# A change to a kernel

A Trainium2 kernel in raw Bass. Each change is traced through the code before it is run; then its result is given, and at the end why.

## The inputs

From the reference program:

~~~python
D_MODEL = 1024
BATCH = 1
SEQ = 512
DEPTH = 1
DEC_BATCH = 1
DEC_SEQ = 256
PAST_LEN = 128
D_MIX = D_MODEL
D_ATT = D_MIX // 2
D_CONV = D_MIX - D_ATT
ATT_HEAD_DIM = 64
N_ATT_HEADS = D_ATT // (2 * ATT_HEAD_DIM)
N_MAPS = 2 * N_ATT_HEADS
V_HEAD_DIM = 2 * ATT_HEAD_DIM
CONV_WIDTH = 3
D_IN = 3 * D_ATT + 3 * D_CONV
Q_BLOCK = 128
NUM_BUCKETS = 32
MAX_DISTANCE = 128
N_GROUPS = 4
EXPERTS_PER_GROUP = 4
N_EXPERTS = N_GROUPS * EXPERTS_PER_GROUP
TOP_K_IN_GROUP = 2
D_EXPERT = 256
PLE_DIM = 256
EPS = 1e-6
kernel_name = "hymba_diffattn_shortconv_hmoe_encoder"
_drawn_inputs = setup_inputs
def setup_inputs(seed: int = 0) -> dict:
    key = jax.random.key(seed)
    ks = jax.random.split(key, 26)
    f32 = jnp.float32
    nrm = lambda k, shape, s: jax.random.normal(k, shape, f32) * s
    gain = lambda k, shape: 1.0 + 0.02 * jax.random.normal(k, shape, f32)
    return {
        "x_prompt": nrm(ks[0], (BATCH, SEQ, D_MODEL), 1.0),
        "x_sample": nrm(ks[1], (DEC_BATCH, DEC_SEQ, D_MODEL), 1.0),
        "p_prompt": nrm(ks[2], (DEPTH, BATCH, SEQ, PLE_DIM), 1.0),
        "p_sample": nrm(ks[3], (DEPTH, DEC_BATCH, DEC_SEQ, PLE_DIM), 1.0),
        "norm_mix": gain(ks[4], (DEPTH, D_MODEL)),
        "w_in": nrm(ks[5], (DEPTH, D_MODEL, D_IN), D_MODEL ** -0.5),
        "q_norm": gain(ks[6], (DEPTH, ATT_HEAD_DIM)),
        "k_norm": gain(ks[7], (DEPTH, ATT_HEAD_DIM)),
        "lambda_q1": nrm(ks[8], (DEPTH, ATT_HEAD_DIM), 0.1),
        "lambda_k1": nrm(ks[9], (DEPTH, ATT_HEAD_DIM), 0.1),
        "lambda_q2": nrm(ks[10], (DEPTH, ATT_HEAD_DIM), 0.1),
        "lambda_k2": nrm(ks[11], (DEPTH, ATT_HEAD_DIM), 0.1),
        "attn_sub_norm": gain(ks[12], (DEPTH, V_HEAD_DIM)),
        "conv_w": nrm(ks[13], (DEPTH, CONV_WIDTH, D_CONV), CONV_WIDTH ** -0.5),
        "w_out": nrm(ks[14], (DEPTH, D_MIX, D_MODEL), D_MIX ** -0.5),
        "rel_bias": nrm(ks[15], (NUM_BUCKETS, N_MAPS), 0.1),
        "norm_ffn": gain(ks[16], (DEPTH, D_MODEL)),
        "w_group": nrm(ks[17], (DEPTH, D_MODEL, N_GROUPS), D_MODEL ** -0.5),
        "b_group": nrm(ks[18], (DEPTH, N_GROUPS), 0.01),
        "w_erouter": nrm(ks[19], (DEPTH, D_MODEL, N_EXPERTS), D_MODEL ** -0.5),
        "b_erouter": nrm(ks[20], (DEPTH, N_EXPERTS), 0.01),
        "w_gate_up": nrm(ks[21], (DEPTH, N_EXPERTS, D_MODEL, 2 * D_EXPERT), D_MODEL ** -0.5),
        "w_down": nrm(ks[22], (DEPTH, N_EXPERTS, D_EXPERT, D_MODEL), D_EXPERT ** -0.5),
        "w_ple_proj": nrm(ks[23], (DEPTH, PLE_DIM, D_MODEL), PLE_DIM ** -0.5),
        "w_ple_gate": nrm(ks[24], (DEPTH, D_MODEL, D_MODEL), D_MODEL ** -0.5),
        "ple_norm": gain(ks[25], (DEPTH, D_MODEL)),
    }
def setup_inputs(seed=0):
    import zlib
    import numpy as np
    out = dict(_drawn_inputs(seed))
    spreads = {}
    factors = {'q_norm': 3.594,
     'k_norm': 2.901,
     'lambda_k1': 8.0,
     'lambda_q2': 8.0,
     'attn_sub_norm': 4.706,
     'norm_ffn': 2.847,
     'b_group': 6.245,
     'b_erouter': 5.25,
     'ple_norm': 7.369}
    for name, (base, spread) in spreads.items():
        noise = np.random.default_rng([zlib.crc32(name.encode()), seed]).standard_normal(out[name].shape)
        drawn = base * np.exp(spread * noise) if base else spread * noise
        out[name] = __import__('jax').numpy.asarray(drawn.astype(out[name].dtype))
    for name, factor in factors.items():
        out[name] = (out[name] * factor).astype(out[name].dtype)
    return out
~~~

## The kernel

This version passes the check below. Parts that the changes do not touch are left out, as marked.

~~~python
from contextlib import ExitStack
import numpy as np
import concourse.bass as bass
from concourse import mybir
F32 = mybir.dt.float32
F32R = mybir.dt.float32r
F16 = mybir.dt.float16
I32 = mybir.dt.int32
U32 = mybir.dt.uint32
ALU = mybir.AluOpType
ACT = mybir.ActivationFunctionType
AX_X = mybir.AxisListType.X
P = 128
D = 1024
KD = D // P
SEQS = (512, 256)
TOK = sum(SEQS)
TILES = TOK // P
PROMPT_TILES = SEQS[0] // P
D_ATT = 512
HEADS = 4
MAPS = 2 * HEADS
HD = 64
VD = 128
# ... lines 25 to 33 left out
N = 512
# ... lines 35 to 42 left out
MOE_ORDER = list(range(E))
CONV_B, X_B, GATE_B, Q_B, K_B, V_B = range(6)
# ... lines 45 to 48 left out
WS = 8
RS = 6
GW = 896
REL = 1024
# ... lines 53 to 79 left out
def build(nc, x, xT, pT, w_in, w_out, w_ple, w_moe, w_gate, w_route, gains, cols, rows, rel_bias,
          consts, counts, hot, late, zeros, y_prompt, y_sample):
    bias_dram = nc.dram_tensor("bias_table", (MAPS, REL), F32, kind="Internal").ap()
# ... lines 83 to 86 left out
    with ctx:
# ... lines 88 to 94 left out
        def sb(name, shape, dt, region, off=0):
            return nc.alloc_sbuf_tensor_at(name, shape, dt, offset=at[region] + off)
# ... lines 97 to 102 left out
        W = sb("w_split", [P, WS, 2, 2, N], F32R, "W")
        RAW = sb("w_raw", [P, RS, 2, N], F32, "RAW")
        hTp = sb("h_T_prompt", [P, 2, KD, SEQS[0]], F32R, "A")
        hTs = sb("h_T_sample", [P, 2, KD, SEQS[1]], F32R, "A", 32768)
        xTr = [sb(f"x_T{j}", [P, 2, TOK], F32, r, o_) for j, (r, o_) in enumerate(
            (("R2", 0), ("R2", 6144), ("R4", 0), ("R4", 6144)))]
        xrow = [sb(f"x_row{i}", [P, D], F32, r, o_) for i, (r, o_) in enumerate(
# ... lines 110 to 122 stand in the diff
        toep = [sb("toep0", [P, 2, GW], F32, "X")] + [
            sb(f"toep{h}", [P, 2, GW], F32, "A", 7168 * (h - 1)) for h in range(1, HEADS)]
        mixA = [[sb(f"mix_att{i}_{j}", [P, HEADS, P], F32R, "A", 32768 + 4096 * i + 2048 * j)
                 for j in range(2)] for i in range(2)]
        conv_hi = [sb(f"mix_conv_hi{i}", [P, 4, P], F32R, "A", 40960 + 2048 * i) for i in range(2)]
        conv_lo = [sb(f"mix_conv_lo{i}", [P, 4, P], F32R, "R3", 4096 * i + 2048) for i in range(TILES)]
        ojunk = sb("o_junk", [P, VD], F32, "A", 31744)
        gain2 = sb("gain_ffn", [P, D], F32, "A", 45056)
        aT = [sb(f"a_T{i}", [P, N], F32, "A", 21504 + 2048 * i) for i in range(2)]
        o_tok = [sb(f"o_tok{i}", [P, N], F32, "A", 25600 + 2048 * i) for i in range(3)]
        s_sb = [[sb(f"s{i}_{m}", [P, N], F32, "TMP", 4096 * i + 2048 * m) for m in range(2)]
                for i in range(2)]
        xr = sb("x_again", [P, D], F32, "RAW")
        x2Ts = [sb("x2_T", [P, KD, P], F32, "RAW", 4096)] * (TILES - 1) + [
# ... lines 137 to 143 left out
        p_hots, q_hots = (sb(n, [P, 6, P], F16, "R1", 1536 * i)
                          for i, n in enumerate(("pair_rank_hot", "over_rank_hot")))
# ... lines 146 to 153 left out
        room = [sb(f"w_raw_room{i}", [P, 2, N], F32, "R3", 4096 * i) for i in range(6)]
# ... lines 155 to 158 left out
        xT_first = [sb(f"moe_xT_first{i}", [P, KD, P], F32R, "R3", 16384 + 4096 * i) for i in range(2)]
# ... lines 160 to 162 left out
        actT = [sb(f"moe_actT{i}", [P, 2, P], F32R, "R1", 1024 * i) for i in range(2)]
# ... lines 164 to 223 left out
        colv = sm("colv", 32)
# ... lines 225 to 233 left out
        x_rstd, x_veps = sm("x_rstd", TILES), sm("x_veps", TILES)
# ... lines 235 to 245 left out
        bank = [ctx.enter_context(nc.psum_tensor(f"bank{i}", [P, N], F32)) for i in range(8)]
# ... lines 247 to 259 left out
        a_xq, g_xr = sem("act_x_square"), sem("pool_x_rstd")
        pe_t = sem("pe_transposed")
        t_free = [sem(f"t_bank_free{i}") for i in range(4)]
        pe_acc = sem("pe_projected")
        acc_free = [sem(f"acc_bank_free{i}") for i in range(3)]
# ... lines 265 to 268 left out
        pe_b, a_b, b_st = sem("pe_bias"), sem("act_bias"), sem("bias_stored")
# ... lines 270 to 274 left out
        d_on, pe_ot, a_mix, d_mix, a_mixc, d_mixc = (sem(n) for n in (
# ... lines 276 to 313 left out
        ident = cst[:, C_ID:C_ID + P]
        def tk(i):
            return slice(i * P, (i + 1) * P)
        def f(t):
            return t.bitcast(F32)
        def slot_free(eng, u):
# ... lines 320 to 322 left out
            if v0 < OUT0:
# ... lines 324 to 326 left out
                else:
                    eng.wait_ge(pe_acc, TILES * (b + 1))
# ... lines 329 to 363 left out
        def moe_raw(unit):
# ... lines 365 to 367 left out
            if t % 3 == 1:
                src, loaded, first = raw(MOE0 + j)
# ... lines 370 to 373 left out
        def moe_hi(unit, sets=None):
            src, loaded, n = moe_raw(unit)
# ... lines 376 to 380 left out
            nc.scalar.activation(W[:, WSLOT[unit], 0], src, ACT.Copy).then_inc(hi_done, 1)
# ... lines 382 to 388 left out
        def split_hi(u):
            src, loaded, n = raw(u)
            nc.scalar.wait_ge(loaded, 16 * n)
            nc.scalar.activation(W[:, u % WS, 0], src, ACT.Copy).then_inc(hi_done, 1)
        def split_lo(u):
            nc.vector.wait_ge(hi_done, u + 1)
            nc.vector.tensor_tensor(W[:, u % WS, 1], raw(u)[0], f(W[:, u % WS, 0]),
                                    ALU.subtract).then_inc(lo_done, 1)
        def three(out, hi, lo, whi, wlo, first, last):
            nc.tensor.matmul(out, hi, whi, start=first, stop=False)
            nc.tensor.matmul(out, lo, whi, start=False, stop=False)
            return nc.tensor.matmul(out, hi, wlo, start=False, stop=last)
        def parts(i):
# ... lines 402 to 408 stand in the diff
            (h, i) for i in range(2, TILES) for h in range(HEADS)]
        NI = len(ITEMS)
        VP = PROMPT_TILES
# ... lines 412 to 427 left out
        def _(sp):
            def unit(src, u):
                dst, loaded, _ = raw(u)
                if u >= RS:
                    sp.wait_ge(lo_done, u - RS + 1)
                sp.dma_start(dst, src).then_inc(loaded, 16)
            def x_row(i):
                if i >= 3:
                    sp.wait_ge(a_xq, i - 2)
                elif i == 2:
                    sp.wait_ge(a_xh, 4)
                sp.dma_start(xrow[i % 3][:], x[tk(i)]).then_inc(xrow_ld[i % 3], 16)
            def toeplitz(h):
                src = bass.AP(bias_dram.tensor, 2 * h * REL + 1,
                              [[1, P], [REL, 2], [1, GW]])
                sp.dma_start(toep[h][:], src).then_inc(toep_ld[h], 16)
# ... lines 444 to 452 left out
            for u in range(4, PLE0):
# ... lines 454 to 457 left out
                if u == 8:
                    sp.wait_ge(a_b, 2)
                    sp.dma_start(bias_dram, bias_sb[:]).then_inc(b_st, 16)
                if u == 20:
                    sp.dma_start(cl[:], late).then_inc(late_ld, 16)
                    for j in range(2):
                        sp.dma_start(y_dram[j * TOK:j * TOK + P], zeros).then_inc(late_ld, 16)
                    sp.wait_ge(b_st, 16)
                    sp.wait_ge(a_xq, TILES)
                    toeplitz(0)
            sp.wait_ge(pe_acc, TILES * V_B + VP)
            for h in range(1, HEADS):
                toeplitz(h)
            sp.wait_ge(pe_acc, 36)
            sp.dma_start(gain2[:], gains[1]).then_inc(gain2_ld, 16)
            def x_again(i):
# ... lines 474 to 477 left out
                sp.dma_start(xr[:], x[tk(i)]).then_inc(xr_ld, 16)
            def store_h2(i):
                if i < TILES - 1:
                    sp.wait_ge(d_h2, 2 * i + 2)
                    sp.dma_start(h2_dram[tk(i)], h2[i % 2][:]).then_inc(h_st[i % 2], 16)
                    return
                for half in range(2):
                    c = slice(half * N, (half + 1) * N)
                    sp.wait_ge(a_x2, TILES + 2 + half)
                    sp.dma_start(h2_dram[tk(i), c], h2_last[:, c]).then_inc(h_st[i % 2], 16)
# ... lines 488 to 492 left out
            def store_x2(i):
                sp.dma_start(x2_dram[tk(i)], x2[i][:]).then_inc(x2_st, 16)
            def moe_unit(unit):
                t, j = unit
                dst, loaded, _ = moe_raw(unit)
                if t > LAST:
                    src = w_gate[j]
                else:
                    src = w_moe[MOE_ORDER[t - 1], j]
# ... lines 502 to 504 left out
                sp.dma_start(dst, src).then_inc(loaded, 16)
# ... lines 506 to 537 left out
            def set_unit(src, j):
                sp.dma_start(RAW[:, (MOE0 + j) % RS], src[j]).then_inc(lp_ld[j], 16)
            n = sp.value_load(trips[0:1, 0:1], min_val=1, max_val=OVER_TILES + 1)
            src = expert(0)
# ... lines 542 to 549 left out
            with sp.Fori(0, n) as i:
                src = expert(i + 1)
# ... lines 552 to 554 left out
                src = expert(i)
# ... lines 556 to 573 left out
            def x2_again(i):
                sp.wait_ge(lo_done, MOE0 + AT[(LAST - 1 if i < 4 else LAST), i] + 1)
                sp.dma_start(x2[i][:], x2_dram[tk(i)]).then_inc(room_ld[i], 16)
# ... lines 577 to 606 left out
            for i in range(TILES):
# ... lines 608 to 613 left out
                dst = y_prompt[tk(i)] if i < PROMPT_TILES else y_sample[tk(i - PROMPT_TILES)]
# ... lines 615 to 620 left out
        def _(pool):
# ... lines 622 to 624 left out
            def inv_root(ss, n, e):
                steps[0] += 1
                pool.tensor_scalar(ss, ss, e, None, ALU.add).then_inc(g_sum, 1)
                pool.wait_ge(g_sum, steps[0])
                return pool.tensor_tensor(ss, ss, mhalf[:, 0:n], ALU.pow)
            pool.wait_ge(a_xq, TILES)
            pool.tensor_scalar(x_veps[:], x_rstd[:], EPS, EPS, ALU.add, ALU.mult).then_inc(g_xr, 1)
            inv_root(x_rstd[:], TILES, EPS).then_inc(g_xr, 1)
# ... lines 633 to 653 left out
            pool.tensor_scalar(x2_part[:], x2_part[:], EPS, None, ALU.add).then_inc(g_sum, 1)
            pool.wait_ge(g_sum, steps[0] - 1)
            pool.wait_ge(a_x2, TILES + 1)
            last = x2_ssq[:, TILES - 1:TILES]
            pool.tensor_tensor(last, last, x2_part[:], ALU.add).then_inc(g_sum, 1)
            pool.wait_ge(g_sum, steps[0])
            pool.tensor_tensor(last, last, mhalf[:, 0:1], ALU.pow).then_inc(g_x2, 1)
            def fetch(buf, rows_, loaded):
                pool.indirect_dma_start(buf[:], None, h2_dram,
                                        bass.IndirectOffsetOnAxis(ap=rows_, axis=0),
                                        bounds_check=TOK - 1, oob_is_err=False).then_inc(loaded, 16)
# ... lines 665 to 725 left out
        def _(act):
            act.dma_start(colv[:, 0:15 + 2 * KD], cols).then_inc(gain_ld, 16)
            def x_hi(k):
# ... lines 729 to 732 left out
                act.activation(hTp[:, 0, k], xTr[k // 2][:, k % 2, 0:SEQS[0]], ACT.Copy,
                               scale=colv[:, 23 + k:24 + k]).then_inc(a_xh, 1)
            def x_hi_sample(k):
                act.activation(hTs[:, 0, k], xTr[k // 2][:, k % 2, SEQS[0]:TOK], ACT.Copy,
                               scale=colv[:, 23 + k:24 + k]).then_inc(a_xh, 1)
            def x_square(i):
                act.wait_ge(xrow_ld[i % 3], 16 * (i // 3 + 1 + (i % 3 > 0)))
                act.activation(xrow[i % 3][:], xrow[i % 3][:], ACT.Square, scale=D ** -0.5,
                               accum_out=x_rstd[:, i:i + 1]).then_inc(a_xq, 1)
# ... lines 742 to 748 left out
            act.activation(W[:, 0, 0, 0], RAW[:, 0, 0], ACT.Copy).then_inc(a_xh, 1)
# ... lines 750 to 752 left out
            act.activation(W[:, 0, 0, 1], RAW[:, 0, 1], ACT.Copy).then_inc(hi_done, 1)
# ... lines 754 to 774 left out
            act.wait_ge(g_xr, 2)
            def exps(w):
                nk = keys(ITEMS[w][1])[1]
                for m in range(2):
                    act.wait_ge(d_s, 2 * w + m + 1)
                    s = s_sb[w % 2][m][:, 0:nk]
                    act.activation(s, s, ACT.Exp, bias=mn[:, 2 * w + m:2 * w + m + 1], scale=-1.0,
                                   accum_out=Z[:, 2 * w + m:2 * w + m + 1]).then_inc(a_e, 1)
# ... lines 783 to 787 left out
            def v_out(i):
                n = TILES * V_B + i
                act.wait_ge(pe_acc, n + 1)
                act.activation(v[:, i], bank[n % 3][:], ACT.Copy,
                               scale=x_rstd[:, i:i + 1]).then_inc(acc_free[n % 3], 1)
            for b in range(6):
                for i in range(TILES if b < V_B else VP):
# ... lines 795 to 813 stand in the diff
                        if r >= 1:
                            act.wait_ge(d_ss, r)
                        act.activation(sq_tmp[:], bank[n % 3][:], ACT.Square).then_inc(a_sq, 1)
# ... lines 817 to 827 stand in the diff
                    next_unit(b, i)
                if b == CONV_B:
                    for half in range(2):
                        act.wait_ge(pe_b, half + 1)
                        act.activation(bias_sb[:, half * N:(half + 1) * N], bank[6 + half][0:MAPS],
                                       ACT.Copy, scale=-1.0).then_inc(a_b, 1)
                    act.wait_ge(dch, 4)
                    act.activation(lam[:, 0:2], lam[:, 0:2], ACT.Exp).then_inc(a_lam, 1)
            def evac_aT(w):
# ... lines 837 to 840 left out
                act.activation(aT[w % 2][:, 0:nk], bank[7][:, 0:nk], ACT.Copy).then_inc(a_at, 1)
            def o_out(w):
                h, i = ITEMS[w]
                o_, z = bank[0][:, 0:VD], rz[:, 2 * w:2 * w + 1]
# ... lines 845 to 848 left out
                act.activation(o_tok[i % 3][:, h * VD:(h + 1) * VD], o_, ACT.Copy, scale=z).then_inc(a_o, 1)
                if w >= 1:
                    act.wait_ge(a_o, 2 * w)
                act.activation(ojunk[:], o_, ACT.Square, scale=z,
                               accum_out=o_ssq[:, c:c + 1]).then_inc(a_o, 1)
            def mix_hi(i):
# ... lines 855 to 857 left out
                act.activation(mixA[i % 2][0][:], bank[7][:].rearrange("p (k t) -> p k t", k=4),
                               ACT.Copy, scale=gs[:]).then_inc(a_mix, 1)
            def split_conv_hi(i):
                if i >= 2:
                    act.wait_ge(pe_wo, 2 * (i - 2) + 2)
                act.activation(conv_hi[i % 2][:], gc[i][:], ACT.Copy).then_inc(a_mixc, 1)
            def x2_stats(i):
                ss = x2_ssq[:, i:i + 1]
                act.wait_ge(d_x2, 2 * i + 2)
                if i == 0:
                    act.wait_ge(lo_done, PLE0)
                elif i >= 2:
                    act.wait_ge(h_st[i % 2], 16 * (i // 2))
                act.activation(h2[i % 2][:], x2[i][:], ACT.Square, scale=D ** -0.5,
                               accum_out=ss).then_inc(a_x2, 1)
            def x2T_out(i, half, b=7):
                act.wait_ge(pe_h2, 2 * i + half + 1)
                if i == 0:
                    act.wait_ge(lo_done, PLE0)
                elif half == 0:
# ... lines 878 to 884 stand in the diff
                for half in range(2):
                    if w - 1 - half in H2_AT:
# ... lines 887 to 890 left out
                    slot_free(act, LATE_UNITS[w])
                    split_hi(LATE_UNITS[w])
# ... lines 893 to 898 stand in the diff
                    split_conv_hi(0)
                if w in SPLIT_AT:
# ... lines 901 to 903 left out
            def first_hi(j):
# ... lines 905 to 907 left out
                act.activation(W[:, WSLOT[1, j], 0], first_raw[j][:], ACT.Copy).then_inc(lp_hi, 1)
            def last_stats(half):
                c = slice(half * N, (half + 1) * N)
# ... lines 911 to 922 left out
            act.activation(pTs[0][:], p_raw[:], ACT.Copy).then_inc(a_p, 1)
# ... lines 924 to 931 left out
            for half in range(2):
                c = slice(half * N, (half + 1) * N)
                act.wait_ge(d_h2, 2 * (TILES - 1) + half + 1)
                act.activation(h2_last[:, c], h2_last[:, c], ACT.Copy,
                               scale=x2_ssq[:, TILES - 1:TILES]).then_inc(a_x2, 1)
            def ple_out(i):
                for half in range(2):
                    act.wait_ge(pe_ple, 2 * i + half + 1)
                    act.activation(ple[i][:, half * N:(half + 1) * N], bank[PLE_BANK[i][half]][:],
                                   ACT.Copy).then_inc(a_ple, 1)
# ... lines 942 to 970 left out
            def y_out(t):
# ... lines 972 to 975 left out
                for half in range(2):
                    act.wait_ge(pe_y, 2 * t - 1 + half)
                    act.activation(yb[t % 2][:, half], bank[4 + half][:], ACT.Copy).then_inc(a_y, 1)
            def loop_hi(i, j):
                act.wait_ge(lp_ld[j], i * 16 + 16)
                act.activation(W[:, WSLOT[1, j], 0], RAW[:, (MOE0 + j) % RS], ACT.Copy).then_inc(lp_hi, 1)
# ... lines 982 to 990 left out
            with act.Fori(0, n) as i:
# ... lines 992 to 997 left out
                act.activation(act32[:], bank[3][:, 0:DE].rearrange("p (k t) -> p k t", k=2),
                               ACT.Copy).then_inc(lp_aat, 1)
                loop_hi(i, 3)
                act.wait_ge(lp_free, i + 1)
                for half in range(2):
                    act.wait_ge(lp_y, i * 2 + (half + 1))
                    act.activation(yb[0][:, half], bank[4 + half][:], ACT.Copy).then_inc(lp_ay, 1)
# ... lines 1005 to 1015 left out
            act.activation(act_first[:], bank[3][:, 0:DE].rearrange("p (k t) -> p k t", k=2),
                           ACT.Copy).then_inc(a_aT2, 1)
# ... lines 1018 to 1044 left out
            def x3T_hi(i, halves=(0, 1)):
                for half in halves:
                    act.wait_ge(pe_x3, 2 * i + half + 1)
                    act.activation(x3T[i % 2][0][:, 4 * half:4 * half + 4], bank[6 + half][:].rearrange(
                        "p (k t) -> p k t", k=4), ACT.Copy).then_inc(a_x3, 1)
            act.wait_ge(pe_late, 1)
            act.activation(late_hotT[:], bank[7][:, 0:2 * P].rearrange("p (e t) -> p e t", e=2),
                           ACT.Copy).then_inc(a_late, 1)
# ... lines 1053 to 1068 left out
            for i in range(TILES):
                if i + 1 < TILES:
                    x3T_hi(i + 1)
                for q, (b, c0, c1) in enumerate(PIECES[i]):
                    act.wait_ge(pe_g, 2 * i + q + 1)
                    if i >= 1:
                        act.wait_ge(d_out, 2 * (i - 1) + c0 // N + 1)
                    act.activation(sig[:, c0:c1], bank[b][:, 0:c1 - c0], ACT.Sigmoid).then_inc(a_g2, 1)
        @block.vector
        def _(dve):
            steps = [0]
            def link(ins):
                steps[0] += 1
                ins.then_inc(dch, 1)
                dve.wait_ge(dch, steps[0])
# ... lines 1084 to 1114 left out
            for j in range(2):
                ins = dve.tensor_tensor_reduce(lamv[:, 2 * j * HD:(2 * j + 1) * HD],
                                               lamv[:, 2 * j * HD:(2 * j + 1) * HD],
                                               lamv[:, (2 * j + 1) * HD:(2 * j + 2) * HD], 1.0, 0.0,
                                               ALU.mult, ALU.add, lam[:, j:j + 1])
                link(ins)
            link(dve.tensor_scalar(gs[:], colv[:, 2:3], (1.0 - LAMBDA_INIT) * VD ** 0.5, None, ALU.mult))
            link(dve.tensor_tensor(wr[:], wr[:], colv[:, 15:15 + KD].unsqueeze(2).broadcast_to(
# ... lines 1123 to 1134 stand in the diff
                if b == Q_B:
                    ins = dve.tensor_scalar(qT[i][:], tbank(m), colv[:, 0:1], -HD ** -0.5,
                                            ALU.mult, ALU.mult)
                else:
                    ins = dve.tensor_scalar(kT[:, :, tk(i)], tbank(m), colv[:, 1:2], None, ALU.mult)
                ins.then_inc(t_free[m % 4], 1)
            def scores(w):
                h, i = ITEMS[w]
                nk = keys(i)[1]
                qt = i if i < PROMPT_TILES else i - PROMPT_TILES
# ... lines 1145 to 1149 left out
                for m in range(2):
                    dve.wait_ge(pe_s, 2 * w + m + 1)
                    dve.tensor_tensor_reduce(s_sb[w % 2][m][:, 0:nk],
                                             bank[3 + 2 * (w % 2) + m][:, 0:nk],
                                             toep[h][:, m, c0:c0 + nk], 1.0, 3.0e38,
                                             ALU.add, ALU.min,
                                             mn[:, 2 * w + m:2 * w + m + 1]).then_inc(d_s, 1)
            def combine(w):
# ... lines 1158 to 1162 left out
                                              op0=ALU.mult, op1=ALU.mult))
                s0, s1 = (s_sb[w % 2][m][:, 0:nk] for m in range(2))
                dve.scalar_tensor_tensor(out=s0, in0=s1, scalar=ratio[:, w:w + 1], in1=s0,
                                         op0=ALU.mult, op1=ALU.add).then_inc(d_a, 1)
            def split_conv_lo(i):
                dve.wait_ge(a_mixc, i + 1)
                dve.tensor_tensor(conv_lo[i][:], gc[i][:], f(conv_hi[i % 2][:]),
                                  ALU.subtract).then_inc(d_mixc, 1)
            for b in range(6):
# ... lines 1172 to 1188 stand in the diff
                        dve.reduce_sum(ss, sq_tmp[:].rearrange("p (m d) -> p m d", m=MAPS),
                                       AX_X).then_inc(d_ss, 1)
                        if i >= 1:
                            qk_out(b, i - 1)
                        dve.wait_ge(a_sd, r + 1)
# ... lines 1194 to 1207 stand in the diff
                        scores(0)
                    elif b == V_B and i == 3:
# ... lines 1210 to 1231 stand in the diff
                    link(dve.tensor_scalar(lam[:, 2:3], lam[:, 2:3], LAMBDA_INIT, None, ALU.subtract))
            def o_norm(i):
                ot = o_tok[i % 3][:].rearrange("p (h d) -> p h d", h=HEADS)
                rs = o_ssq[:, HEADS * i:HEADS * (i + 1)]
                dve.wait_ge(g_os, i + 1)
                dve.tensor_tensor(ot, ot, rs.unsqueeze(2).broadcast_to([P, HEADS, VD]),
# ... lines 1238 to 1244 left out
            def x2_sum(i, half):
# ... lines 1246 to 1248 left out
                dve.tensor_tensor(x2[i][:, c], bank[1 + half][:], xr[:, c], ALU.add).then_inc(d_x2, 1)
# ... lines 1250 to 1277 left out
            def tile_hots(i):
# ... lines 1279 to 1292 left out
                dve.tensor_tensor(t_rank_hot[:], bc(cl[:, L_IOTA:L_IOTA + P].unsqueeze(1), [2, P]),
                                  bc(t_md[:].unsqueeze(2), [2, P]), ALU.is_equal).then_inc(d_hot, 1)
# ... lines 1295 to 1300 left out
            def top(i, part):
# ... lines 1302 to 1317 left out
                else:
                    best(r_O[:, 1, i], r_lem[:], r_m2[:, i:i + 1])
                    dve.tensor_tensor(r_M[:, i], r_O[:, 0, i], r_O[:, 1, i], ALU.add).then_inc(d_m, 1)
# ... lines 1321 to 1392 left out
            dve.tensor_tensor(p_hots[:], bc(cl[:, L_IOTA:L_IOTA + P].unsqueeze(1), [6, P]),
                              bc(p_rk[:].unsqueeze(2), [6, P]), ALU.is_equal).then_inc(d_hot, 1)
# ... lines 1395 to 1403 left out
            dve.tensor_tensor(src_u[:, main], val_f[:, main], sec_f[:, main], ALU.add).then_inc(d_tab, 1)
# ... lines 1405 to 1476 left out
            dve.tensor_tensor(src_u[:, over], val_f[:, over], sec_f[:, over], ALU.add).then_inc(d_tab, 1)
# ... lines 1478 to 1534 left out
            def x3_first(half):
# ... lines 1536 to 1538 left out
                h_ = slice(half * N, (half + 1) * N)
                link(dve.scalar_tensor_tensor(out=ga[1][:, h_], in0=ga[1][:, h_], scalar=wgt[:, 0:1],
                                              in1=x2[0][:, h_], op0=ALU.mult, op1=ALU.add))
                dve.scalar_tensor_tensor(out=ga[1][:, h_], in0=gb[1][:, h_],
                                         scalar=wgt[:, TILES:TILES + 1], in1=ga[1][:, h_],
                                         op0=ALU.mult, op1=ALU.add).then_inc(d_x3, 1)
            def x3(q):
# ... lines 1546 to 1548 left out
                for half in range(2):
                    h_ = slice(half * N, (half + 1) * N)
# ... lines 1551 to 1583 left out
            for i in range(TILES):
# ... lines 1585 to 1590 left out
                for q, (_, c0, c1) in enumerate(PIECES[i]):
                    c = slice(c0, c1)
                    dve.wait_ge(a_g2, 2 * i + q + 1)
                    if i >= 1:
                        dve.wait_ge(o_st[c0 // N], 16 * i)
# ... lines 1596 to 1598 left out
                    dve.tensor_tensor(outb[:, c], outb[:, c], x2[i][:, c],
                                      ALU.add).then_inc(d_out, 1)
# ... lines 1601 to 1605 left out
        def _(pe):
            def turn(out, src, k, inc, first=0):
                for q in range(k):
                    ins = pe.transpose(out[:, q * P:(q + 1) * P], src[:, (first + q) * P:(first + q + 1) * P],
                                       ident)
                ins.then_inc(inc, 1)
            def turn_back(out, src, inc):
                for q in range(4):
                    ins = pe.matmul(out[:, q * P:(q + 1) * P], src[:, q * P:(q + 1) * P],
                                    cst[:, C_J:C_J + P], start=True, stop=True)
                ins.then_inc(inc, 1)
# ... lines 1617 to 1624 stand in the diff
                k0, nk = keys(i)
                if w >= 2:
                    pe.wait_ge(d_s, 2 * (w - 1))
                for c in range(0, nk, 256):
                    for m in range(2):
                        r = slice(m * HD, (m + 1) * HD)
# ... lines 1631 to 1651 left out
            def out_part(i, half, ks, hi, lo):
                for k in ks:
# ... lines 1654 to 1661 left out
                    elif i == TILES - 1 and k % 2:
                        ins.then_inc(w_used, 1)
            def conv_part(i, half, ks=range(4)):
# ... lines 1665 to 1667 left out
                out_part(i, half, ks, conv_hi[i % 2], conv_lo[i])
            def att_part(i, half, ks=range(4, KD)):
                pe.wait_ge(d_mix, i + 1)
                out_part(i, half, ks, *mixA[i % 2])
            pe.wait_ge(dch, 2)
            for _ in range(10):
# ... lines 1674 to 1684 stand in the diff
                        if i == k == 0:
                            continue
                        if i == 0:
                            pe.wait_ge(d_xl, 2 * k + 2)
                            if k > 0:
# ... lines 1690 to 1699 stand in the diff
                        ins.then_inc(w_used, 1)
            pe.wait_ge(c_ld, 16 * 7)
            for half in range(2):
                pe.matmul(bank[6 + half][0:MAPS], relb[0:BUCKETS, :], hot_sb[:, half * N:(half + 1) * N],
                          start=True, stop=True).then_inc(pe_b, 1)
            def project(b, i, ks):
                n = TILES * b + i
                if ks[0] == 0 and n >= 3:
                    pe.wait_ge(acc_free[n % 3], n // 3)
                h_, q = parts(i)
                for k in ks:
                    u = 4 * b + k // 2
# ... lines 1712 to 1719 stand in the diff
                        ins.then_inc(w_used, 1)
            for b in range(1, 6):
# ... lines 1722 to 1731 stand in the diff
                            turn_back(out, src, pe_t)
                        else:
                            turn(out, src, 4, pe_t)
                    if b == V_B and i % 2:
                        if i == 1:
                            for m in range(TJ[Q_B] + 2, TJ[K_B] + TILES):
                                t_ready(pe, m)
# ... lines 1739 to 1771 left out
            for n in range(TILES * V_B + 1, TILES * V_B + VP):
                pe.wait_ge(acc_free[n % 3], n // 3 + 1)
            for w in range(1, NI + 1):
                if w == 5:
                    for n in range(34, 36):
                        pe.wait_ge(acc_free[n % 3], n // 3 + 1)
# ... lines 1778 to 1889 left out
            def raw_down(half, a, done):
# ... lines 1891 to 1893 left out
                ins.then_inc(done, 1)
# ... lines 1895 to 2006 left out
def kernel(**inputs):
# ... lines 2008 to 2017 left out
    conv = a["conv_w"][0].reshape(3, 4, P).transpose(2, 0, 1).reshape(P, 12)
    cst, hot, late = constants()
    data = {
        "x": x,
        "xT": x.T.reshape(4, 2, P, TOK).transpose(0, 2, 1, 3),
        "pT": p.T.reshape(2, P, TOK).transpose(1, 0, 2),
        "w_in": units(w_in),
        "w_out": units(np.roll(a["w_out"][0], D_ATT, axis=0)),
# ... lines 2026 to 2059 left out
~~~

## The check

Each version is built for the chip and then run in the instruction-level simulator with its race detector on. The run must end, and the outputs must be finite and agree with the reference within bounds. A version can fail by a data race, a semaphore race, a deadlock, NaN or inf, wrong values, a read of memory that it has not written, or a refusal by the build. The simulator fills memory that was never written with NaN and refuses most reads of bytes that still belong to an earlier tile. The race detector takes semaphore waits and drains, with what follows from them, as order. Queue order serves between TensorE's matmuls and transposes, except in the row-tile case below; on another engine it does not order a compute instruction's write after an earlier compute instruction's read, whatever the distance. It also counts as data races, when nothing orders them, two engines on one PSUM bank and 32-partition quadrant, reads included; two matmuls from different row tiles of one tiling mode into one bank and quadrant; and two Pool instructions in which different Q7 cores both read or both write the same 16 partitions, the cores being counted from each operand's start partition. A wait on an engine's compute instruction covers its earlier compute instructions. Most reads of SBUF or PSUM bytes last written under another tensor's name are refused, padding included.

## Change 1, to the kernel above

~~~diff
--- before.py
+++ after.py
@@ -110,13 +110,18 @@
             (("X", 3072), ("R3", 8192), ("TMP", 0)))]
         tok_tmp = [sb(f"tok_tmp{i}", [P, N], F32, "TMP", 2048 * i) for i in range(2)]
         sq_tmp = sb("sq_tmp", [P, N], F32, "TMP", 4096)
-        u_tok = sb("u_tok", [P, TILES, N], F32, "R1")
+        cT = sb("c_T", [P, 4, TOK], F32, "R1")
         uT = sb("u_T", [P, 4, TOK], F32, "R2")
         convT = sb("conv_T", [P, 4, TOK], F32, "R1")
         kT = sb("k_T", [P, HEADS, TOK], F32, "R2")
         v = sb("v_tok", [P, TILES, N], F32, "R1")
         qT = [sb(f"q_T{i}", [P, HEADS, P], F32, "R3", 4096 * i) for i in range(TILES)]
         gc = [sb(f"conv_out{i}", [P, 4, P], F32, "R3", 4096 * i + 2048) for i in range(TILES)]
+        gcs = sb("conv_outs", [P, TILES, 2, 4, P], F32, "R3")
+        rs = [sb("row_scale_prompt", [P, SEQS[0]], F32, "R4"),
+              sb("row_scale_sample", [P, SEQS[1]], F32, "R4", 4096)]
+        rs2 = [sb("row_scale2_prompt", [P, SEQS[0]], F32, "R4", 8192),
+               sb("row_scale2_sample", [P, SEQS[1]], F32, "R4", 5120)]
         x2 = [sb(f"x2_{i}", [P, D], F32, "R3", 4096 * i) for i in range(TILES)]
         hot_sb = sb("hot_sb", [BUCKETS, REL], F32, "R3")
         bias_sb = sb("bias_sb", [MAPS, REL], F32, "R3", 4096)
@@ -402,7 +407,23 @@
             return (hTp, i) if i < PROMPT_TILES else (hTs, i - PROMPT_TILES)
         def t_ready(eng, m):
             eng.wait_ge(t_free[m % 4], m // 4 + 1)
-        TJ = {X_B: 0, GATE_B: 6, Q_B: 12, K_B: 18}
+        TJ = {Q_B: 0, K_B: 6}
+        def span(i):
+            return ((slice(i, i + 1), slice(0, SEQS[0]), 0) if i < 4 else
+                    (slice(2 * i - 8, 2 * i - 6), slice(SEQS[0], TOK), 1))
+        def across(out, i, k, w, first, last):
+            for c in range(*span(i)[0].indices(4)):
+                if i < 4:
+                    o_, xh, xl = out[:], hTp[:, 0, k], hTp[:, 1, k]
+                else:
+                    o_, xh, xl = (out[:, (c % 2) * SEQS[1]:(c % 2 + 1) * SEQS[1]], hTs[:, 0, k],
+                                  hTs[:, 1, k])
+                once = i < 4 or c % 2 == 0
+                done = i < 4 or c % 2 == 1
+                nc.tensor.matmul(o_, w[:, 0, k % 2, tk(c)], xh, start=first and once, stop=False)
+                nc.tensor.matmul(o_, w[:, 0, k % 2, tk(c)], xl, start=False, stop=False)
+                ins = nc.tensor.matmul(o_, w[:, 1, k % 2, tk(c)], xh, start=False, stop=last and done)
+            return ins
         def keys(i):
             return (0, SEQS[0]) if i < PROMPT_TILES else (SEQS[0], SEQS[1])
         ITEMS = [(0, 0), (0, 1), (1, 0), (2, 0), (3, 0), (1, 1), (2, 1), (3, 1)] + [
@@ -795,19 +816,14 @@
                     n = TILES * b + i
                     if b == CONV_B:
                         act.wait_ge(pe_acc, n + 1)
-                        act.activation(u_tok[:, i], bank[n][:], ACT.Copy,
-                                       scale=x_rstd[:, i:i + 1]).then_inc(acc_free[n % 3], 1)
-                    elif b == X_B:
-                        m = TJ[b] + i
-                        act.wait_ge(pe_t, m + 1)
-                        act.activation(uT[:, :, tk(i)], bank[3 + m % 4][:].rearrange(
-                            "p (k t) -> p k t", k=4), ACT.Copy).then_inc(t_free[m % 4], 1)
-                    elif b == GATE_B:
-                        act.wait_ge(pe_acc, n + 1)
-                        if i >= 2:
-                            act.wait_ge(pe_t, TJ[b] + i - 1)
-                        act.activation(tok_tmp[i % 2][:], bank[n % 3][:], ACT.Copy,
-                                       scale=x_rstd[:, i:i + 1]).then_inc(acc_free[n % 3], 1)
+                        cs, ts, sample = span(i)
+                        act.activation(cT[:, cs, ts], bank[n][:].rearrange("p (c t) -> p c t", c=1 + sample),
+                                       ACT.Copy).then_inc(acc_free[n % 3], 1)
+                    elif b == X_B and i == 1:
+                        act.wait_ge(pe_b, 3)
+                        for func, dst in ((ACT.Square, rs2), (ACT.Copy, rs)):
+                            for q in range(2):
+                                act.activation(dst[q][:], bank[3 + q][:, 0:SEQS[q]], func).then_inc(a_b, 1)
                     elif b in (Q_B, K_B):
                         r = n - TILES * Q_B
                         act.wait_ge(pe_acc, n + 1)
@@ -817,11 +833,11 @@
                         act.wait_ge(d_ss, r + 1)
                         act.activation(qk_ss[:, 8 * r:8 * r + 8], qk_ss[:, 8 * r:8 * r + 8], ACT.Sqrt,
                                        bias=x_veps[:, i:i + 1], scale=1.0 / HD).then_inc(a_sd, 1)
-                    else:
+                    elif b == V_B:
                         if i == 0:
                             table(ACT.Exp, 1)
-                            for m in range(TJ[GATE_B] + 2, TJ[GATE_B] + TILES):
-                                t_ready(act, m)
+                            for j in range(3):
+                                act.wait_ge(acc_free[j], 2 * GATE_B + 2)
                         v_out(i)
                         if i == 2:
                             exps(0)
@@ -878,7 +894,6 @@
                     act.wait_ge(pe_r, i)
                 act.activation(x2Ts[i][:, 4 * half:4 * half + 4], bank[b][:].rearrange(
                     "p (k t) -> p k t", k=4), ACT.Copy).then_inc(a_h2, 1)
-            exps(1)
             for w in range(1, NI + 1):
                 if w - 1 in O_AT:
                     mix_hi(O_AT[w - 1])
@@ -893,6 +908,8 @@
                 if 2 <= w < NI:
                     exps(w)
                 evac_aT(w - 1)
+                if w == 1:
+                    exps(1)
                 if w == 4:
                     v_out(4)
                     v_out(5)
@@ -1123,12 +1140,44 @@
                 [P, KD, ROUTES]), ALU.mult))
             def tbank(m):
                 return bank[3 + m % 4][:].rearrange("p (k t) -> p k t", k=4)
-            def gate_mul(i):
-                m = TJ[GATE_B] + i
-                dve.wait_ge(pe_t, m + 1)
+            def conv(i, n):
+                cs, ts, sample = span(i)
+                c_ = cT[:, cs, ts]
+                wide = [1 + sample, SEQS[sample]]
+                if i == 0:
+                    dve.wait_ge(a_b, 6)
+                dve.wait_ge(acc_free[i % 3], i // 3 + 1)
+                link(dve.tensor_tensor(c_, c_, rs2[sample][:].unsqueeze(1).broadcast_to([P] + wide), ALU.mult))
+                dve.wait_ge(pe_acc, n + 1)
+                dve.tensor_tensor(uT[:, cs, ts], bank[n % 3][:].rearrange("p (c t) -> p c t", c=1 + sample),
+                                  c_, ALU.mult).then_inc(acc_free[n % 3], 1)
+                dve.wait_ge(acc_free[n % 3], n // 3 + 1)
+                s0, e0 = ts.start, ts.stop
+                for c in range(*cs.indices(4)):
+                    link(dve.tensor_scalar(convT[:, c, ts], uT[:, c, ts], colv[:, 3 + 4 + c:4 + 4 + c],
+                                           None, ALU.mult))
+                    for tap, dst, src in ((0, (s0 + 1, e0), (s0, e0 - 1)),
+                                          (2, (s0, e0 - 1), (s0 + 1, e0))):
+                        link(dve.scalar_tensor_tensor(
+                            out=convT[:, c, dst[0]:dst[1]], in0=uT[:, c, src[0]:src[1]],
+                            scalar=colv[:, 3 + 4 * tap + c:4 + 4 * tap + c],
+                            in1=convT[:, c, dst[0]:dst[1]], op0=ALU.mult, op1=ALU.add))
+                link(dve.tensor_tensor(convT[:, cs, ts], convT[:, cs, ts],
+                                       rs[sample][:].unsqueeze(1).broadcast_to([P] + wide), ALU.mult))
+            def gate_mul(i, n):
+                cs, ts, sample = span(i)
+                dve.wait_ge(pe_acc, n + 1)
                 if i == 0:
                     dve.wait_ge(b_st, 16)
-                dve.tensor_tensor(gc[i][:], tbank(m), convT[:, :, tk(i)], ALU.mult).then_inc(t_free[m % 4], 1)
+                if sample:
+                    out = gcs[:, 4:6, 1, cs].rearrange("p t c n -> p c t n")
+                    a, b_ = (bank[n % 3][:].rearrange("p (c t n) -> p c t n", c=2, t=2),
+                             convT[:, cs, ts].rearrange("p c (t n) -> p c t n", t=2))
+                else:
+                    out = gcs[:, 0:4, 1, i]
+                    a, b_ = (bank[n % 3][:].rearrange("p (t n) -> p t n", t=4),
+                             convT[:, i, ts].rearrange("p (t n) -> p t n", t=4))
+                dve.tensor_tensor(out, a, b_, ALU.mult).then_inc(acc_free[n % 3], 1)
             def qk_out(b, i):
                 m = TJ[b] + i
                 dve.wait_ge(pe_t, m + 1)
@@ -1172,17 +1221,14 @@
                 for i in range(TILES if b < V_B else VP):
                     n = TILES * b + i
                     if b == X_B:
-                        if i == 0:
-                            dve.wait_ge(g_xr, 2)
-                        dve.wait_ge(pe_acc, n + 1)
-                        dve.scalar_tensor_tensor(out=u_tok[:, i], in0=bank[n % 3][:],
-                                                 scalar=x_rstd[:, i:i + 1], in1=u_tok[:, i],
-                                                 op0=ALU.mult, op1=ALU.mult).then_inc(acc_free[n % 3], 1)
+                        conv(i, n)
+                    elif b == GATE_B:
+                        gate_mul(i, n)
                     elif b in (Q_B, K_B):
                         r = n - TILES * Q_B
                         ss = qk_ss[:, 8 * r:8 * r + 8]
                         if r == 0:
-                            gate_mul(TILES - 1)
+                            dve.wait_ge(a_xq, TILES)
                         elif i == 0:
                             qk_out(Q_B, TILES - 1)
                         dve.wait_ge(a_sq, r + 1)
@@ -1194,14 +1240,10 @@
                         link(dve.reciprocal(ss, ss))
                         if r >= 2:
                             dve.wait_ge(pe_t, TJ[Q_B] + r - 1)
-                        else:
-                            dve.wait_ge(pe_t, TJ[GATE_B] + 5 + r)
                         dve.tensor_tensor(tok_tmp[i % 2][:].rearrange("p (m d) -> p m d", m=MAPS),
                                           bank[n % 3][:].rearrange("p (m d) -> p m d", m=MAPS),
                                           ss.unsqueeze(2).broadcast_to([P, MAPS, HD]),
                                           ALU.mult).then_inc(acc_free[n % 3], 1)
-                    elif b == GATE_B and i >= 1:
-                        gate_mul(i - 1)
                     elif b == V_B and i == 0:
                         qk_out(K_B, TILES - 1)
                     elif b == V_B and i == 2:
@@ -1210,22 +1252,6 @@
                         combine(0)
                     if b > CONV_B and i < 4:
                         split_lo(4 * (b + 1) + i)
-                if b == X_B:
-                    for m in range(TJ[X_B] + 2, TJ[X_B] + 6):
-                        t_ready(dve, m)
-                    for c in range(4):
-                        link(dve.tensor_scalar(convT[:, c], uT[:, c], colv[:, 3 + 4 + c:4 + 4 + c],
-                                               None, ALU.mult))
-                        s0 = 0
-                        for s in SEQS:
-                            e0 = s0 + s
-                            for tap, dst, src in ((0, (s0 + 1, e0), (s0, e0 - 1)),
-                                                  (2, (s0, e0 - 1), (s0 + 1, e0))):
-                                link(dve.scalar_tensor_tensor(
-                                    out=convT[:, c, dst[0]:dst[1]], in0=uT[:, c, src[0]:src[1]],
-                                    scalar=colv[:, 3 + 4 * tap + c:4 + 4 * tap + c],
-                                    in1=convT[:, c, dst[0]:dst[1]], op0=ALU.mult, op1=ALU.add))
-                            s0 = e0
                 if b == CONV_B:
                     dve.wait_ge(a_lam, 1)
                     link(dve.tensor_tensor(lam[:, 2:3], lam[:, 1:2], lam[:, 0:1], ALU.subtract))
@@ -1617,8 +1643,8 @@
             def t_bank(m):
                 if m >= 4:
                     pe.wait_ge(t_free[m % 4], m // 4)
-                elif m == 3:
-                    pe.wait_ge(a_b, 2)
+                elif m == 0:
+                    pe.wait_ge(a_b, 6)
                 return bank[3 + m % 4]
             def scores(w):
                 h, i = ITEMS[w]
@@ -1674,11 +1700,11 @@
                 pe.matmul(bank[7][:], warm[:, 0:P], warm[:, P:5 * P], start=True, stop=True)
             w = W[:, 0]
             pe.wait_ge(a_xh, 2)
-            pe.matmul(bank[0][:], hTp[:, 0, 0, tk(0)], w[:, 0, 0], start=True, stop=False)
+            pe.matmul(bank[0][:], w[:, 0, 0, tk(0)], hTp[:, 0, 0], start=True, stop=False)
             pe.wait_ge(d_xl, 1)
-            pe.matmul(bank[0][:], hTp[:, 1, 0, tk(0)], w[:, 0, 0], start=False, stop=False)
+            pe.matmul(bank[0][:], w[:, 0, 0, tk(0)], hTp[:, 1, 0], start=False, stop=False)
             pe.wait_ge(d_xl, 2)
-            pe.matmul(bank[0][:], hTp[:, 0, 0, tk(0)], w[:, 1, 0], start=False, stop=False)
+            pe.matmul(bank[0][:], w[:, 1, 0, tk(0)], hTp[:, 0, 0], start=False, stop=False)
             for u, i, ks in ([(0, i, (k,)) for k in range(2) for i in range(TILES)]
                              + [(u, i, (2 * u, 2 * u + 1)) for u in range(1, 4) for i in range(TILES)]):
                     for k in ks:
@@ -1690,10 +1716,7 @@
                                 pe.wait_ge(lo_done, u + 1)
                         elif i == PROMPT_TILES:
                             pe.wait_ge(d_xl, 2 * k + 3)
-                        w = W[:, u]
-                        h_, q = parts(i)
-                        ins = three(bank[i][:], h_[:, 0, k, tk(q)], h_[:, 1, k, tk(q)],
-                                    w[:, 0, k % 2], w[:, 1, k % 2], k == 0, k == KD - 1)
+                        ins = across(bank[i], i, k, W[:, u], k == 0, k == KD - 1)
                     if u == 3:
                         ins.then_inc(pe_acc, 1)
                     elif i == TILES - 1 and k % 2:
@@ -1712,8 +1735,11 @@
                     if i == 0 and k % 2 == 0:
                         pe.wait_ge(lo_done, u + 1)
                     w = W[:, u % WS]
-                    ins = three(bank[n % 3][:], h_[:, 0, k, tk(q)], h_[:, 1, k, tk(q)],
-                                w[:, 0, k % 2], w[:, 1, k % 2], k == 0, k == KD - 1)
+                    if b in (X_B, GATE_B):
+                        ins = across(bank[n % 3], i, k, w, k == 0, k == KD - 1)
+                    else:
+                        ins = three(bank[n % 3][:], h_[:, 0, k, tk(q)], h_[:, 1, k, tk(q)],
+                                    w[:, 0, k % 2], w[:, 1, k % 2], k == 0, k == KD - 1)
                     if k == KD - 1:
                         ins.then_inc(pe_acc, 1)
                     elif i == TILES - 1 and k % 2:
@@ -1722,10 +1748,19 @@
                 for i in range(TILES if b < V_B else VP):
                     n = TILES * b + i
                     project(b, i, range(KD))
+                    if n == TILES * X_B:
+                        pe.wait_ge(g_xr, 2)
+                        pe.wait_ge(acc_free[0], 2)
+                        pe.wait_ge(acc_free[1], 2)
+                        for t in range(TILES):
+                            ins = pe.matmul(bank[3 + t // PROMPT_TILES][:, tk(t % PROMPT_TILES)],
+                                            x_rstd[:, t:t + 1].broadcast_to([P, P]), ident,
+                                            start=True, stop=True)
+                        ins.then_inc(pe_b, 1)
                     pb, pi = divmod(n - 1, TILES)
                     if n >= 1 and pb in TJ:
                         m = TJ[pb] + pi
-                        src = u_tok[:, pi] if pb == X_B else tok_tmp[pi % 2]
+                        src = tok_tmp[pi % 2]
                         out = t_bank(m)
                         pe.wait_ge(acc_free[(n - 1) % 3], (n - 1) // 3 + 1)
                         if pb == Q_B:
~~~

### Trace

1. Hunks in order.
- H1: `u_tok` becomes `cT` [P,4,768] in R1, the offset of `convT` and `v`. New `gcs` [P,6,2,4,128] at R3+0; `rs` at R4+0, R4+4096; `rs2` at R4+8192, R4+5120.
- H2: `TJ` is now Q_B:0, K_B:6; new `span`, `across` (weights stationary, h moving).
- H3: ACT copies `bank[n]` into `cT` for CONV_B; at X_B, i=1 fills `rs2`, `rs` from banks 3, 4; four increments of `a_b`.
- H4: V_B, i=0 waits `acc_free[j] >= 6`.
- H5, H6: `exps(1)` moves behind `evac_aT(0)`.
- H7: DVE `conv(i, n)`; `gate_mul` writes through `gcs`.
- H8: calls them; at r=0 waits `a_xq >= 6`; wait `g_xr` removed.
- H9, H10: old transpose waits and old conv block removed.
- H11: `t_bank(0)` waits `a_b >= 6`.
- H12 to H14: operands swapped, `across` used.
- H15: six broadcast matmuls into banks 3, 4; `pe_b` reaches 3.

2. `span` and `across`. i=0..3 gives chunk i, tokens 0:512, one [128,512] output. i=4 gives chunks 0:2, i=5 chunks 2:4, tokens 512:768, columns (c%2)*256. Two groups share a bank for i=4, 5. The Trainium skill, PSUM — Partial Sum Buffer, says a first matmul clears the written-bits of the whole bank, and that one working form sets the flag only on the first matmul issued there, with disjoint columns. `start=first and once` holds for k=0, c even only; the c odd matmul finds clear bits and overwrites. All 128 partitions are written. Accumulation is right.

3. First block waits. At i=0, `d_xl >= 2k+2` precedes a read of `hTp[:, :, k]`, now all 512 tokens; `x_hi(k)` writes the whole prompt row in one instruction. i=4 waits `2k+3` for `hTs[:, :, k]`. The DVE low-part lines are left out.

4. `acc_free` counts. ACT adds one for n=0..5, so each reaches 2. `conv` adds one at the `uT` multiply for n=6..11 (4 each), `gate_mul` for n=12..17 (6 each). `project` waits n//3: n=9 needs 3, given by `conv(0,6)`. In `conv`, `acc_free[i%3] >= i//3+1` is at most 2; can a DVE increment meet it? `conv(0)` waits `a_b >= 6`, which ACT issues after all six copies, so the counts are already 2. The self-wait n//3+1 is 3 for n=6, 4 for n=11, its own increment. H4's 6 equals the last `gate_mul`.

5. Broadcast matmuls. They follow `project(1,0)`. Bank 3 (n=3) is freed by `acc_free[0] >= 2`, bank 4 (n=4) by `acc_free[1] >= 2`; both waits are printed. `g_xr >= 2` orders `x_rstd`. Output[m,j] = sum over p of x_rstd[p,t]·ident[p,j] = x_rstd[j,t]: t=0..3 fill bank 3, t=4,5 fill bank 4 columns 0:256. Each has `start=True, stop=True`, data of neighbours stays. The stationary operand has step 0 on the free dimension; whether that is accepted, the Trainium skill does not say. Banks 3, 4 are next written by `t_bank(0)`, `t_bank(1)`, behind `a_b >= 6`. Bank 6 is covered by the same wait.

6. `a_b`: 2 from the bias copies, then 3..6, one engine; SP waits 2. Cycle test: the broadcast needs `a_xq >= 6`, from ACT lines before `act.wait_ge(g_xr, 2)`. PE n=7 needs `acc_free[1] >= 2` from ACT. n=9 needs `conv(0)`, which needs `a_b >= 6`, reached at ACT's X_B, i=1. ACT's `next_unit(X_B, 0)` comes first and is left out; unit 8 reuses slot 0, whose readers are the CONV_B matmuls. No cycle shows.

7. R4 reuse. `xTr[2]`, `xTr[3]` hold bytes 0..12288. `rs` takes 0..2048 and 4096..5120, `rs2` 8192..10240 and 5120..6144: disjoint. The last `xTr` readers produce `hTp`/`hTs`, which PE consumed before `pe_b` 3, and ACT waits `pe_b >= 3`. The same chain orders `uT` over `xTr[0..1]` in R2. Later R4 tenants are not traced here.

8. Values. c·rs2·x gives u with both scalings; convolution shifts along tokens inside `ts`; `convT *= rs` supplies the gate's scale. `convT` overlays `cT` with the same shape, and `conv(i)` writes only [cs, ts], after `c_` is consumed and the self-wait passes. Later `conv` calls read other bytes, still written under `cT`. Right.

9. Who writes the bytes `gc[i]` names? `gcs[:, t, 1]` starts at t·4096+2048, which is `gc[t]`; the addresses agree. The only printed writer was `dve.tensor_tensor(gc[i][:], tbank(m), ...)`, and H7 removes it. The new writer is `out = gcs[:, 4:6, 1, cs]` or `gcs[:, 0:4, 1, i]`, tensor "conv_outs". The readers stand outside the diff: `act.activation(conv_hi[i % 2][:], gc[i][:], ACT.Copy)` in `split_conv_hi` and `dve.tensor_tensor(conv_lo[i][:], gc[i][:], ...)` in `split_conv_lo`, tensor "conv_out{i}". `gc` remains its own `alloc_sbuf_tensor_at`, not a view of `gcs`. The check refuses most reads of bytes last written under another tensor's name. `split_conv_hi(0)` at w=4 reads R3+2048..4096, last written as "conv_outs". That happens on every schedule that gets so far.

10. R3 order for `gcs`. `gate_mul(0)` now writes four pieces: 2048, 6144, 10240, 14336 onward. `hot_sb` (0..4096) and `bias_sb` (4096..8192) are behind `b_st >= 16`. `xrow[1]` holds 8192..12288, and its last read is an `x_square`, behind `a_b >= 6` through `g_xr`. Ordered.

11. `exps(1)` moved. ACT order is now `exps(0)`, `v_out(3)`, `evac_aT(0)`, `exps(1)`, then w=2. `evac_aT(0)` needs PE's transposes of item 0, from `combine(0)`, which needs only `exps(0)`. `a_e` counts keep their order. The attention waits on PE and DVE are left out.

12. Removed waits. `pe_t >= TJ[GATE_B]+5+r` guarded `tok_tmp` against gate transposes, now gone; `a_xq >= 6` orders it behind `xrow[2]` in TMP. The V_B `t_ready` waits guarded `convT` reads before `v`; H4 replaces them. `kT` over `uT`: DVE `link` waits follow every `uT` read. DVE's `g_xr` wait follows from `a_b`.

13. Weighing. Semaphore counts, bank use and arithmetic close. The step-0 stationary operand of step 5 and the 4-D `gate_mul` patterns could draw a build refusal, which would come first, but nothing printed establishes one. The name mismatch of step 9 is certain: the run should stop at `split_conv_hi(0)`, reading `gc[0]` bytes that belong to `gcs`.

Verdict before the run: it reads memory that it has not written, or goes out of bounds (chance of passing: 9 in 100).

### Result

The version read memory that it had not written, or went out of bounds.

~~~text
RuntimeError: Attempt to read data for sbuf tensor conv_out0_74 (id: 31) accessed memory that's potentially conflicting with
  - conv_outs_80 (line 96, 
~~~

## Trying a fix

Step 9 found this fault. `conv_out0_74` is `gc[0]`, read by `split_conv_hi(0)`; `conv_outs_80` is `gcs`, under whose name `gate_mul` last wrote R3+2048 onward. The message is cut after "line 96,". Both printed readers need the writer's tensor name.

~~~diff
--- before.py
+++ after.py
@@ -877,5 +877,5 @@
                 if i >= 2:
                     act.wait_ge(pe_wo, 2 * (i - 2) + 2)
-                act.activation(conv_hi[i % 2][:], gc[i][:], ACT.Copy).then_inc(a_mixc, 1)
+                act.activation(conv_hi[i % 2][:], gcs[:, i, 1], ACT.Copy).then_inc(a_mixc, 1)
             def x2_stats(i):
                 ss = x2_ssq[:, i:i + 1]
@@ -1216,5 +1216,5 @@
             def split_conv_lo(i):
                 dve.wait_ge(a_mixc, i + 1)
-                dve.tensor_tensor(conv_lo[i][:], gc[i][:], f(conv_hi[i % 2][:]),
+                dve.tensor_tensor(conv_lo[i][:], gcs[:, i, 1], f(conv_hi[i % 2][:]),
                                   ALU.subtract).then_inc(d_mixc, 1)
             for b in range(6):
~~~

`gcs[:, i, 1]` has the shape and address of `gc[i]`, and its four chunks are all written by `gate_mul`. ACT's wait for `acc_free` at 6 already orders those writes before `split_conv_hi`. Allocation and counts stay unchanged. The remaining risk is a left-out reader of `gc`, or a later race or name conflict in R3 or R4 that the stop hid; neither is indicated by the printed lines, so passing is likely. Chance of passing: 84 in 100.

The patched version passed the check.

The run confirms that reading through `gcs[:, i, 1]` clears the refusal and that nothing hidden behind it fails the check; the patched version was not run on a chip. The patch changes only the tensor name of two reads: bytes, shapes and waits stay, so it quiets the check while the program does the same. It gives up nothing of the change. The printed allocation `gc` now has no printed reader or writer. No run tested either hunk alone.

## Why change 1 failed

The rule that decides the case is the check's own: most reads of SBUF or PSUM bytes last written under another tensor's name are refused, whatever the addresses and the order, and the read of `gc[0]` here is one of them. Before the change `gate_mul` wrote `gc[i][:]` and both readers used the same allocation, so writer and reader shared one name. By the code, a chip would read the same bytes in the failing and the patched version: only the checker objects (chip not run).

The trace in hindsight. Step 9 decided the case. The build accepted the step-0 stationary operand and the 4-D `gate_mul` patterns, which settles the doubt of steps 5 and 13. The patched version differs from the failing one only in the tensor through which two reads are made, so the counts and orders of steps 2, 4, 5, 8, 10 and 12 hold in the simulator. Steps 3, 6, 7 and 11 rested in part on left-out lines; the passing run met no fault there. Step 9's "at w=4" rests on printed lines: the diff shows `if w == 4:` with `v_out(4)` and `v_out(5)`, and `split_conv_hi(0)` is the next line of the kernel. The trace named no second fault.

To carry over. When a change writes a buffer through a new, wider tensor allocated over the same SBUF bytes, list every reader of those bytes, those outside the diff included, and check that each reads through the tensor under whose name they were last written. Equal addresses do not satisfy this check's naming rule.
